# A change to a kernel

A Trainium2 kernel in raw Bass. Each change is traced through the code before it is run; then its result is given, and at the end why.

## The inputs

From the reference program:

~~~python
D_MODEL = 2048
BATCH = 1
SEQ = 256
DEPTH = 1
HEAD_DIM = 128
N_HEADS = D_MODEL // HEAD_DIM
N_FOX_HEADS = N_HEADS // 2
N_NSA_HEADS = N_HEADS - N_FOX_HEADS
NSA_GROUP = 4
NSA_KV_HEADS = N_NSA_HEADS // NSA_GROUP
D_MIX = (N_FOX_HEADS + N_NSA_HEADS) * HEAD_DIM
CMP_BLOCK = 32
CMP_STRIDE = 16
SLC_BLOCK = 64
SLC_TOPK = 16
WINDOW = 512
Q_BLOCK = 128
D_FF = -(-8 * D_MODEL // (3 * 256)) * 256
RMS_EPS = 1e-6
NEG_INF = -1e30
FORCE_SCORE = 1e9
FOX_W = N_FOX_HEADS * HEAD_DIM
NSA_W = N_NSA_HEADS * HEAD_DIM
KV_W = NSA_KV_HEADS * HEAD_DIM
IN_SPLITS = (FOX_W, FOX_W, FOX_W, N_FOX_HEADS, NSA_W, KV_W, KV_W, KV_W, KV_W, KV_W, KV_W, 3 * N_NSA_HEADS)
IN_WIDTH = sum(IN_SPLITS)
N_ATTN_HEADS = 8
ATTN_WIDTH = N_ATTN_HEADS * HEAD_DIM
N_CONV_GROUPS = 8
CONV_CH = N_CONV_GROUPS * HEAD_DIM
MIX_WIDTH = ATTN_WIDTH + CONV_CH
IN_COLS = 3 * ATTN_WIDTH + 2 * CONV_CH
CONV_K = 31
MOBA_BLOCK = 256
MOBA_TOPK = 3
Q_CHUNK = 128
N_MOD = 6
LN_EPS = 1e-5
NEG_INF_2 = -1e30
def setup_inputs(seed=0):
    out = dict(first_inputs(seed))
    for name, value in second_inputs(seed + 1).items():
        if name != "x":
            out[name + "_2"] = value
    return out
def setup_inputs(seed=0):
    import zlib
    import numpy as np
    out = dict(_drawn_inputs(seed))
    spreads = {}
    factors = {'attn_norm': 4.545,
     'fox_q_norm': 8.0,
     'fox_k_norm': 8.0,
     'nsa_q_norm': 8.0,
     'cmp_k_norm': 8.0,
     'slc_k_norm': 8.0,
     'win_k_norm': 8.0,
     'cmp_pos_k': 28.553,
     'cmp_pos_v': 7.786,
     'ffn_norm': 3.858,
     'mix_pre_g_2': 8.0,
     'mix_post_g_2': 181.127,
     'conv_b_2': 57.04,
     'conv_ln_g_2': 171.843,
     'conv_ln_b_2': 179.377,
     'ffn_pre_g_2': 182.105,
     'ffn_post_g_2': 200.0}
    for name, (base, spread) in spreads.items():
        noise = np.random.default_rng([zlib.crc32(name.encode()), seed]).standard_normal(out[name].shape)
        drawn = base * np.exp(spread * noise) if base else spread * noise
        out[name] = __import__('jax').numpy.asarray(drawn.astype(out[name].dtype))
    for name, factor in factors.items():
        out[name] = (out[name] * factor).astype(out[name].dtype)
    return out
~~~

## The kernel

This version passes the check below. Parts that the changes do not touch are left out, as marked.

~~~python
def build_two_blocks(nc, io, out):
    import concourse.bass as bass
    from concourse import mybir
    from contextlib import ExitStack
    import itertools
    F32, F32R = mybir.dt.float32, mybir.dt.float32r
    ACT = mybir.ActivationFunctionType
    ALU = mybir.AluOpType
    AX = mybir.AxisListType
    P = 128
    T, D = io["x"].shape[1], io["x"].shape[2]
    TT = T // P
# ... lines 13 to 18 left out
    CW = 512
# ... lines 20 to 38 left out
    def chunk(w, n0, st, prev=None, k0=0, nu=NU, n_step=0, ada=None, **more):
        c = dict(w=w, n0=n0, n_step=n_step, st=st, prev=prev, k0=k0, nu=nu, C=pos["C"], U=pos["U"],
                 R=pos["R"], ada=None, keep=pending.pop() if pending else None, **more)
        if ada is not None and ada["half"] == 1:
            pending.append(dict(kind=ada["kind"], dst=ada["dst"], row=ada["row"]))
# ... lines 44 to 61 left out
    prev = None
# ... lines 63 to 65 left out
        prev = cons
# ... lines 67 to 80 left out
    def ada_pair(kind, col, dst, step=0, n=1):
# ... lines 82 to 86 left out
        return [dict(kind=kind, col=col, dst=dst, blk=b, row=i, half=h, step=step) for h in range(2)]
    def out_pairs(w, dst, prev, ada, first):
        got = []
        for p in range(2):
            a = ada[p] or [None, None]
            for h in range(2):
# ... lines 93 to 96 left out
                prev = ("add", dst, n, *(("sum", 1) if dst == "x" else ("gated_copy", 3)))
        return got, prev
    HELD = 4
    S_OUT1, prev = out_pairs("w_out", "x", None,
                             [ada_pair("row", 4 * CW * 2, 0), ada_pair("row", 4 * CW * 2 + CW, CW)], "mix1")
    LAST_OUT1 = prev
    def ffn(tag, dst, ada_list, f, prev=None):
# ... lines 104 to 108 left out
        for g, n in enumerate(groups):
            def pair(j, trips, prev):
# ... lines 111 to 113 left out
                elif al:
                    blocks = [al.pop(0) for _ in range(min(trips, len(al)))]
# ... lines 116 to 124 left out
                if trips > 1:
                    for k, m in (("C", 2), ("U", 2 * NU), ("R", 2 * NU)):
                        pos[k] += m * (trips - 1)
                    if a[0]:
                        pos["A"] += 8 * (trips - 1)
                        pending[0]["row"] += trips - 1
                        pending[0]["dst"] += (trips - 1) * (4 if a[0]["kind"] == "col" else CW)
# ... lines 132 to 137 left out
            while j < n:
# ... lines 139 to 142 left out
                if trips > 1:
                    body, _ = pair(j, trips, nxt)
                    steps.append(dict(loop=trips, body=body))
                else:
                    body, _ = pair(j, 1, nxt)
# ... lines 148 to 152 left out
            for p in range(2):
# ... lines 154 to 157 left out
                for h in range(2):
# ... lines 159 to 161 left out
                    how = ("copy" if dst == "y" and g == 0 else "part", None)
                    if g == len(groups) - 1:
                        how = ("sum", 2) if dst == "x" else ("gated_sum", 5)
                    prev = ("add", dst, m, *how)
# ... lines 166 to 169 left out
    S_FFN1, LAST_FFN1 = ffn("", "x", col_blocks, 0, LAST_OUT1)
# ... lines 171 to 173 left out
    MOD_AT = next(c for c in S_FFN1 if "loop" not in c and c["ada"] and c["ada"]["row"] >= N_MOD)
# ... lines 175 to 179 left out
    prev = None
# ... lines 181 to 207 left out
        prev = cons
# ... lines 209 to 221 left out
    LAST_C = {"in1": C_IN1, "out1": S_OUT1[-1]["C"] + 1, "ffn1": S_FFN1[-1]["C"] + 1,
              "in2": S_IN2[-1]["C"] + 1, "out2": S_OUT2[-1]["C"] + 1, "ffn2": S_FFN2[-1]["C"] + 1}
    LAST_U = {"ffn1": S_FFN1[-1]["U"] + S_FFN1[-1]["nu"], "ffn2": S_FFN2[-1]["U"] + S_FFN2[-1]["nu"], "in1": U_IN1, "out2": S_OUT2[-1]["U"] + NU, "in2": S_IN2[-1]["U"] + NU}
    TAIL = S_FFN2[-1]
    assert TAIL["ada"] is None and TAIL["first"] is None
    BY_TILE = {S_FFN1[-1]["C"]: 1, S_OUT2[-1]["C"]: 2, TAIL["C"]: 3}
    HEADS = {S_IN1[0]["C"]: 0, S_IN2[0]["C"]: 2 * NU, S_FFN2[0]["C"]: 3 * NU}
    EARLY_HEAD = 3
    SQUARES = [(0, 0, q) for q in range(D // CW)]
# ... lines 231 to 233 left out
    SQ_AT = {key: n + 1 for n, key in enumerate(SQUARES)}
    TURNS = [c for _, c in IN1 if c[0] != "value"] + [c for _, c in IN2 if c[0] not in ("value", "keep_a")]
    NORMED = [c for _, c in IN1 if c[0] in ("normed", "kv")]
    consumer_of = {}
    def note(steps, last):
        for s in steps:
            for trip in range(s.get("loop", 1)):
                for c in s.get("body", [s]):
                    p = c["prev"]
                    C = c["C"] + 2 * trip
# ... lines 244 to 248 left out
    note(S_FFN1, LAST_FFN1)
# ... lines 250 to 253 left out
    for C in range(len(consumer_of)):
# ... lines 255 to 273 left out
    with top:
# ... lines 275 to 283 left out
        x_res = sb("x_res", [P, TT, D])
# ... lines 285 to 311 left out
        ident = sb("ident", [P, P])
# ... lines 313 to 409 left out
        y_acc = sb("y_acc", [P, TT, D], F32, Ds)
        gate_row2 = sb("gate_row2", [P, D], F32, Ds)
# ... lines 412 to 415 left out
        bank = [top.enter_context(nc.psum_tensor(f"bank{i}", [P, CW], F32)) for i in range(8)]
        def acc(C):
            return [bank[2 * (C % 2)], bank[2 * (C % 2) + 1]]
        TURN = [bank[4], bank[5]]
# ... lines 420 to 432 left out
        ss_act, ms_ready, std_ready, rstd_ready = (sem("ss_act"), sem("ms_ready"), sem("std_ready"),
# ... lines 434 to 436 left out
        y_gated, small_folded = sem("y_gated"), sem("small_folded")
# ... lines 438 to 478 left out
        def wait_read(eng, C, r=None):
            key, value = READ[C]
            eng.wait_ge(READ_SEM[key], at(value, r, 2))
# ... lines 482 to 500 left out
        def keep(eng, prev, t, put, done):
            kind = prev[0]
            src = TURN[t]
# ... lines 504 to 509 left out
            elif kind == "plain" and prev[1] == "kcvc":
                put(heads["kc"][:, :, cols_t], v(0, 2), 1.0)
                put(heads["vc"][:, :, cols_t], v(2, 4), 1.0).then_inc(done, 1)
            elif kind == "plain":
# ... lines 514 to 540 left out
        def _(sp):
            sp.dma_start(rows0[0:KD, :], ROWS0[0][0]).then_inc(gain_loaded, 16)
            for i, (n0, n1) in enumerate(zip(X_CUTS, X_CUTS[1:])):
                for t in range(TT):
                    sp.dma_start(x_res[:, t, n0:n1],
# ... lines 546 to 553 left out
            def load_params(i):
                for dst, src in params[3 * i:3 * i + 3]:
                    sp.dma_start(dst, src).then_inc(params_loaded, 16)
# ... lines 557 to 576 left out
            def load(c, r):
                for u in range(c["nu"]):
# ... lines 579 to 588 left out
                    ada_at = ADA_LATE if c is S_OUT2[0] else ADA_FIRST if c is S_FFN1[0] else ADA_AT
# ... lines 590 to 611 left out
            def load_out1(c, r):
# ... lines 613 to 616 left out
                elif c is S_OUT1[1]:
# ... lines 618 to 633 left out
            run(S_FFN1, sp, load)
# ... lines 635 to 638 left out
            sp.dma_start(gate_row2[:, :], io["ffn_post_g_2"][0].partition_broadcast(P)).then_inc(gate_loaded, 16)
            run(S_FFN2, sp, load)
            for h in range(2):
                sp.wait_ge(x_out, h + 1)
                sp.dma_start(out[0, 0:P, h * D // 2:(h + 1) * D // 2],
                             x_res[:, 0, h * D // 2:(h + 1) * D // 2]).then_inc(out_stored, 16)
            for n, (c0, c1) in enumerate(((0, 1024), (1024, 1536), (1536, D))):
                sp.wait_ge(x_out, 3 + n)
                sp.dma_start(out[0, P:T, c0:c1], x_res[:, 1, c0:c1]).then_inc(out_stored, 16)
            sp.wait_ge(out_stored, 16 * 5)
        @block.gpsimd
        def _(pool):
# ... lines 651 to 744 left out
                pool.wait_ge(ln_add, n + 1)
            for i in range(2, len(ROW_AT)):
                sum_row(i)
        @block.tensor
        def _(pe):
            pe.wait_ge(ident_made, 5)
            pe.wait_ge(gain_loaded, 16)
            pe.transpose(MISC[0][:, 0:KD], rows0[0:KD, :], ident[0:KD, 0:KD]).then_inc(gain_turned, 1)
            def turn_params():
                pe.wait_ge(gain_ready, 1)
                pe.wait_ge(params_loaded, 16 * N_PARAM)
                pe.transpose(MISC[0][:, 0:110], rows0[0:110, :], ident[0:110, 0:110])
                pe.transpose(MISC[0][:, 128:192], rows1[:, :], ident[0:64, 0:64])
                for g in range(CONV_G):
                    ins = pe.transpose(MISC[1][:, 32 * g:32 * g + CONV_K], conv_rows[:, g * P:(g + 1) * P],
                                       ident[0:CONV_K, 0:CONV_K])
                ins.then_inc(cols_turned, 1)
            def turn_x(i):
                j = i % NU
                if i < NU:
                    pe.wait_ge(x_loaded[j if j < 2 else j // 2 + 1], 32)
                else:
                    wait_read(pe, S_OUT1[j // 2]["C"])
                if i >= 2:
                    pe.wait_ge(act_hi_done, i - 1)
                    pe.wait_ge(act_lo_done, i - 1)
                for c in range(KPU):
                    k = KPU * j + c
                    for t in range(TT):
# ... lines 774 to 779 stand in the diff
                def after(u):
                    if u + 2 < NU:
                        turn_x(u + 2)
                gemm(c, None, lambda u: pe.wait_ge(act_hi_done, u + 1), after)
            def in1_gemm(c, r):
                if c is S_IN1[1]:
                    gemm(c, r, after=lambda u: turn_params() if u == 2 else None)
                elif c is S_IN1[3]:
                    gemm(c, r, after=small_gemm)
                elif c is S_IN1[SMALL_OUT + 2]:
                    gemm(c, r, after=lambda u: cum_gemm() if u == 6 else None)
                elif c is S_IN1[-2]:
                    gemm(c, r, after=key_blocks)
                elif c is S_IN1[-1]:
                    gemm(c, r, after=compressed_scores)
                else:
                    gemm(c, r)
            def out1_gemm(c, r):
                if c is S_OUT1[3]:
                    gemm(c, r, after=lambda u: turn_x(NU + u) if u < 6 else None)
                else:
                    gemm(c, r)
            def turn_raw(n, u):
                i = n * NU + u
                if u >= 2:
                    pe.wait_ge(full_ready, i - 2 * NU - 1)
                if u in (2, 3):
                    pe.wait_ge(act_hi_done, i - 1)
                if n == 3:
                    pe.wait_ge(x_new, TT * (KPU * u * P // CW + 1))
                for c in range(KPU):
                    k = KPU * u + c
                    for t in range(TT):
                        ins = pe.transpose(TURN[i % 2][:, (c * TT + t) * P:(c * TT + t + 1) * P],
                                           x_res[:, t, k * P:(k + 1) * P], ident[:, :])
                ins.then_inc(xn_turned, 1)
# ... lines 816 to 822 stand in the diff
                    for c_, t in itertools.product(range(KPU), range(TT)):
                        k = KPU * u + c_
                        ins = pe.matmul(TURN[u][:, (c_ * TT + t) * P:(c_ * TT + t + 1) * P],
                                        x_res[:, t, k * P:(k + 1) * P], ysb[:, 1, t * P:(t + 1) * P], start=True,
                                        stop=True)
                    ins.then_inc(xn_turned, 1)
                def after(u):
                    if u == 0:
                        pe.matmul(MISC[1][:, 0:T], ones[:, :], ysb[:, 1, 0:T], start=True, stop=True).then_inc(
                            rs_spread, 1)
                    if u + 2 < NU:
                        turn_raw(n, u + 2)
                gemm(c, None, lambda u: pe.wait_ge(act_hi_done, n * NU + u + 1), after)
            def small_gemm(u):
                if u == 0:
                    pe.wait_ge(ws_split, 1)
                    pe.wait_ge(cols_ready, 2)
                for kk in range(KPU):
                    k = KPU * u + kk
                    st = ws[:, k, :, :].rearrange("p s n -> p (s n)")
                    pe.matmul(MISC[0][0:2 * N_SMALL, 0:T], st, act_hi[:, k, :], start=(k == 0), stop=False)
                    ins = pe.matmul(MISC[0][0:2 * N_SMALL, 0:T], st, act_lo[:, k, :], start=False,
                                    stop=(k == KD - 1))
                if u == NU - 1:
                    ins.then_inc(small_mm, 1)
            def cum_gemm():
                pe.wait_ge(spread_made, 1)
                pe.wait_ge(small_out, 1)
# ... lines 851 to 857 left out
            def small_fold():
                pe.wait_ge(small_folded, 1)
                for t in range(TT):
                    for part in range(2):
                        ins = pe.matmul(MISC[0][:, t * N_SMALL:(t + 1) * N_SMALL],
                                        ysb[0:2 * N_SMALL, 0, t * P:(t + 1) * P],
                                        ident[0:2 * N_SMALL, part * N_SMALL:(part + 1) * N_SMALL],
                                        start=(part == 0), stop=(part == 1))
                ins.then_inc(small_mm, 1)
            def consume(prev, C, r):
                if prev is None or prev[0] in ("value", "keep_a", "add", "gate"):
                    return
                if prev[0] == "up":
# ... lines 871 to 874 left out
                    for t in range(TT):
                        for c in range(HPC):
                            ins = pe.transpose(TURN[t][:, c * P:(c + 1) * P], zsb[:, t, c * P:(c + 1) * P], ident[:, :])
# ... lines 878 to 888 left out
                for t in range(TT):
                    for c in range(k):
                        ins = pe.transpose(TURN[t][:, c * P:(c + 1) * P], ysb[:, t, c * P:(c + 1) * P], ident[:, :])
                ins.then_inc(turned, 1)
            def products(c, r, u, tiles):
                hi, lo = (act_hi, act_lo) if c["st"] == "act" else (mid_hi, mid_lo)
                A_, nu, U = acc(c["C"]), c["nu"], c["U"] + u
                s = U % SPLIT_SLOTS
                n = HEADS.get(c["C"])
                def part(a, w, stop=False):
                    for kk in range(KPU):
                        k = KPU * u + kk
                        for t in tiles:
                            ins = pe.matmul(A_[t][:, :], a[:, k, t * P:(t + 1) * P], w[:, s, kk, :],
# ... lines 903 to 912 left out
                for kk in range(KPU):
                    k = KPU * u + kk
                    for t in tiles:
                        h_, l_ = hi[:, k, t * P:(t + 1) * P], lo[:, k, t * P:(t + 1) * P]
                        pe.matmul(A_[t][:, :], h_, w_hi[:, s, kk, :], start=(k == 0), stop=False)
                        pe.matmul(A_[t][:, :], l_, w_hi[:, s, kk, :], start=False, stop=False)
                pe.wait_ge(lo_done, at(U + 1, r, 2 * nu))
                return part(hi, w_lo, stop=True)
            def gemm(c, r, before=lambda u: None, after=lambda u: None, units=None):
                C, nu = c["C"], c["nu"]
                by_tile = {TAIL["C"]: SPLIT_SLOTS}.get(C, 1) if C in BY_TILE else 0
                for u in units or range(nu):
# ... lines 925 to 940 left out
                    elif u == nu - by_tile:
# ... lines 942 to 968 left out
            def first_scores(j0):
                C = (C_IN1 if j0 == 0 else LAST_C["in2"])
# ... lines 971 to 976 left out
            def attend(j0, j1, probT, hook=lambda i: None):
                def turn(j):
# ... lines 979 to 981 left out
                    for c in range(3):
                        ins = pe.transpose(bank[j % 2][:, c * P:(c + 1) * P], prob_of(j)[:, c * P:(c + 1) * P],
                                           ident[:, :])
# ... lines 985 to 1010 left out
            def compress(c):
# ... lines 1012 to 1016 left out
                for j in range(c["nu"]):
                    U = c["U"] + j
# ... lines 1019 to 1027 left out
            def key_blocks(u):
# ... lines 1029 to 1033 left out
                if u == 6:
                    pe.wait_ge(kc_n, 1)
                    pe.transpose(MISC[1][:, 3 * HD:3 * HD + 64], kcn[:, :], ident[0:64, 0:64]).then_inc(kc_turned, 1)
# ... lines 1037 to 1057 left out
            def compressed(i):
                if i == 3:
                    pe.wait_ge(cmp_p, 1)
                    pe.wait_ge(vc_ready, 1)
                    for hh in range(2):
                        for t in range(TT):
                            src = cmp_prob[:, t * NSA_H + hh * 4:t * NSA_H + hh * 4 + 4, :].rearrange(
                                "p h n -> p (h n)")
                            ins = pe.transpose(MISC[0][:, (hh * TT + t) * P:(hh * TT + t + 1) * P], src, ident[:, :])
# ... lines 1067 to 1079 left out
            gemm(S_FFN1[0], None, lambda u: pe.wait_ge(act_lo_done, NU + u + 1),
                 lambda u: turn_x(NU + u + 4) if u in (2, 3) else None)
            run(S_FFN1[1:], pe, gemm)
# ... lines 1083 to 1104 left out
        def _(act):
# ... lines 1106 to 1110 left out
            def square(i, t, q, src):
                act.activation(ysb[:, 0, :], src, ACT.Square, accum_out=sq_sum[:, i, t, q:q + 1]).then_inc(ss_act, 1)
                act.wait_ge(ss_act, SQ_AT[i, t, q])
# ... lines 1114 to 1119 left out
            def last_square(prev, C, t):
                _, dst, q, how, i = prev
                if how == "gated_copy":
# ... lines 1123 to 1126 left out
                    square(i, t, q, acc(C - 1)[t][:, :])
                else:
                    if t == 0:
                        act.wait_ge(last_added, 1 if dst == "x" else 2)
                    else:
                        wait_read(act, C - 1)
                    d = x_res if dst == "x" else y_acc
                    square(i, t, q, d[:, t, q * CW:(q + 1) * CW])
            def first_split(c, n):
                def norm_hi(u):
# ... lines 1137 to 1141 left out
                    for cc in range(KPU):
                        k = KPU * u + cc
                        if u < 2:
                            ins = act.activation(act_hi[:, k, :], TURN[i % 2][:, cc * T:(cc + 1) * T], ACT.Identity,
# ... lines 1146 to 1156 left out
            def tile_hi(i):
                act.wait_ge(xn_turned, i + 1)
                for c in range(KPU):
                    k = KPU * (i % NU) + c
                    ins = act.activation(act_hi[:, k, :], TURN[i % 2][:, c * T:(c + 1) * T], ACT.Copy,
# ... lines 1162 to 1166 left out
            def in1_split(c, r):
# ... lines 1168 to 1170 left out
                def after(u):
# ... lines 1172 to 1177 left out
                    if c is S_IN1[0] and u in (5, 7) or c is S_IN1[1] and u in (0, 1):
                        q = {5: 0, 7: 1, 0: 2, 1: 3}[u]
                        act.wait_ge(x_loaded[q + 1], 32)
                        square(0, 0, q, x_res[:, 0, q * CW:(q + 1) * CW])
# ... lines 1182 to 1195 left out
                            blk_hi, 1)
                    if c is S_IN1[-2] and u == 4:
                        act.wait_ge(kc_summed, 1)
                        link(act.activation(kcn[:, :], MISC[1][0:64, 2 * HD:3 * HD], ACT.Square, accum_out=kc_ss[:, 0:1]))
                        act.activation(kc_ss[:, 1:2], kc_ss[:, 0:1], ACT.Sqrt, bias=consts[0:64, 0:1],
                                       scale=1.0 / HD).then_inc(kc_std, 1)
                split(c, r, before, after=after)
            def out1_split(c, r):
                split(c, r, after=lambda u: tile_hi(NU + u - 4) if c is S_OUT1[3] and u >= 4 else None)
            def ffn1_split(c):
                def after(u):
                    if u < 2:
                        tile_hi(NU + u + 4)
                    if u >= 6:
                        tile_hi(NU + u)
                    if u == 5:
                        root(1)
                        act.wait_ge(rstd_ready, 2)
                split(c, None, after=after)
            def pre(prev, C, r):
                if prev is None:
                    return
                A_, free = acc(C - 1), acc_free[(C - 1) % 2]
                kind = prev[0]
                if kind == "gate":
                    q = prev[1]
                    if q >= 1:
                        act.wait_ge(h_ready, at(2 * q, r, 2))
# ... lines 1224 to 1238 stand in the diff
                                             A_[t][:, :], ACT.Copy, scale=rstd[:, 0, t:t + 1] if prev[1] == "fv" else 1.0)
                        if t == TT - 1:
                            ins.then_inc(free, 1)
                elif kind == "keep_a":
                    if prev[1] >= 1:
                        act.wait_ge(glu_ready, 2 * prev[1])
                    for t in range(TT):
                        ins = act.activation(a_keep[:, t, :], A_[t][:, :], ACT.Copy)
                        if t == TT - 1:
                            ins.then_inc(free, 1)
                elif kind == "glu":
                    for t in range(TT):
                        act.activation(zsb[:, t, :], A_[t][:, :], ACT.Sigmoid).then_inc(glu_sig, 1)
                elif kind == "plain":
                    i = TURNS.index(prev)
                    if i >= 1:
                        act.wait_ge(turned, i)
                    for t in range(TT):
                        ins = act.activation(ysb[:, t, :], A_[t][:, :], ACT.Copy,
                                             scale=rstd[:, 0, t:t + 1] if prev[1] == "kcvc" else 1.0)
                        if t == TT - 1:
                            ins.then_inc(free, 1)
                elif kind in ("normed", "kv"):
                    k = HPC if kind == "normed" else NSA_G
                    m = NORMED.index(prev)
                    for t in range(TT):
                        if kind == "kv":
                            act.activation(vals["vs" if prev[1] == "ks" else "vw"][:, t, :, :].rearrange(
                                "p h d -> p (h d)"), A_[t][:, NSA_G * HD:], ACT.Copy, scale=rstd[:, 0, t:t + 1])
                        for h in range(k):
                            link(act.activation(zsb[:, t, h * HD:(h + 1) * HD], A_[t][:, h * HD:(h + 1) * HD],
                                                ACT.Square, scale=rstd[:, 0, t:t + 1],
                                                accum_out=head_ss[:, t * HPC + h:t * HPC + h + 1]))
                    if m >= 1:
# ... lines 1273 to 1278 stand in the diff
                if prev[0] == "up":
                    q = prev[1]
                    k0 = at(prev[2], r, 4)
                    for t in range(TT):
                        act.wait_ge(h_turned, at(2 * q + t + 1, r, 2))
                        act.activation(mid_hi[:, bass.ds(k0, 4), t * P:(t + 1) * P],
                                       TURN[t][:, :].rearrange("p (k t) -> p k t", t=P), ACT.Copy).then_inc(
                            mid_hi_done, 1)
                    return
                i = TURNS.index(prev)
                act.wait_ge(turned, i + 1)
                keep(act, prev, 0, lambda o, s, g: act.activation(o, s, ACT.Copy, scale=g), turn_out_a)
            def product(n):
                k, g = PRODUCTS[n]
                if n == 0 or g // 4 != PRODUCTS[n - 1][1] // 4:
                    act.wait_ge(turn_out_a, TURNS.index(("glu", g // 4)) + 1)
                    act.wait_ge(turn_out_d, TURNS.index(("glu", g // 4)) + 1)
                if n >= N_TMP:
                    act.wait_ge(conv_pool, adds_through(n - N_TMP))
                act.activation(conv_tmp[:, n % N_TMP, :], uT[:, g, k:k + T], ACT.Copy,
                               scale=conv_w_cols[:, g, k:k + 1]).then_inc(conv_prod, 1)
            def split(c, r, before=lambda u: None, units=None, after=lambda u: None):
                prods = list(c.get("products", []))
                for u in units or range(c["nu"]):
                    before(u)
                    R, U = c["R"] + u, c["U"] + u
                    if is_held(c, u):
                        act.wait_ge(held_loaded[u - (NU - HELD)], 16)
                    else:
                        act.wait_ge(raw_loaded[R % RAW_SLOTS], at(16 * (R // RAW_SLOTS + 1), r, 16 * 2 * c["nu"] // 4))
                    if U >= SPLIT_SLOTS:
                        act.wait_ge(parts_used, at(U - SPLIT_SLOTS + 1, r, 2 * c["nu"]))
                    act.activation(w_hi[:, U % SPLIT_SLOTS].rearrange("p k n -> p (k n)"),
                                   raw_of(c, u).rearrange("p k n -> p (k n)"), ACT.Copy).then_inc(hi_done, 1)
                    after(u)
                    for _ in range(-(-len(prods) // (c["nu"] - u))):
# ... lines 1315 to 1320 stand in the diff
                        for t in range(TT):
                            square(4, t, q, y_acc[:, t, q * CW:(q + 1) * CW])
                    if c is S_IN1[SMALL_OUT] and u == 6:
                        act.wait_ge(cols_ready, 2)
                        act.activation(c_act[:, :], cols[:, 64:64 + KD], ACT.Silu).then_inc(c_ready, 1)
                    if c is S_IN1[SMALL_OUT + 1] and u == 6:
                        act.wait_ge(lf_d, 1)
                        link(act.activation(lf[:, 2], lf[:, 1], ACT.Exp, scale=-1.0))
                        act.activation(lf[:, 3], lf[:, 2], ACT.Ln, bias=consts[:, 2:3]).then_inc(lf_a, 1)
                        act.activation(gate_e[:, :, :], small[:, :, FOX_H:], ACT.Exp, scale=-1.0).then_inc(gate_exp, 1)
                if u == c["nu"] - 1:
                    post(c["prev"], c["C"], r)
            def early_split(c, i, j1):
                if j1 - 3 <= i < j1 - 3 + EARLY:
                    split(c, None, units=[i - (j1 - 3)])
            def attend(j0, j1, probT, row_min, row_sum, hook=lambda i: None):
                for i in range(j0, j1 + 3):
                    if i < j1:
                        for t, c0, n in ((0, 0, P), (1, P, T)):
                            act.wait_ge(reduced, 2 * i + t + 1)
                            if i - j0 >= 2:
                                act.wait_ge(p_turned, i - 1)
                            act.activation(prob_of(i)[:, c0:c0 + n], cost_of(i)[:, c0:c0 + n], ACT.Exp,
                                           bias=row_min[:, i % 2, t:t + 1], scale=-1.0,
                                           accum_out=row_sum[:, i % 2, t:t + 1]).then_inc(exped, 1)
                    if j0 + 2 <= i < j1 + 2:
                        j = i - 2
                        act.wait_ge(p_turned, j + 1)
                        if j - j0 >= 2:
# ... lines 1350 to 1375 left out
            ffn1_split(S_FFN1[0])
            run(S_FFN1[1:], act, split)
# ... lines 1378 to 1419 left out
            for t in range(TT):
# ... lines 1421 to 1424 left out
                square(4, t, 3, y_acc[:, t, D - CW:D])
# ... lines 1426 to 1435 left out
        def _(dve):
# ... lines 1437 to 1441 left out
            def dot(t, q):
                cols_q = slice(q * CW, (q + 1) * CW)
                dve.tensor_tensor_reduce(zsb[:, 0, :], y_acc[:, t, cols_q], x_res[:, t, cols_q], 1.0, 0.0, ALU.mult,
                                         ALU.add, x_dot_y[:, t, q:q + 1]).then_inc(dot_done, 1)
                dve.wait_ge(dot_done, TT * q + t + 1)
            def mean_root(i):
                dve.wait_ge(ss_act, SQ_AT[i, 0 if i == 0 else TT - 1, D // CW - 1])
# ... lines 1449 to 1452 left out
            def first_split(c, n):
                def scale(u):
# ... lines 1455 to 1458 left out
                    for cc in range(KPU):
                        k = KPU * u + cc
                        if u < 2:
                            ins = dve.tensor_scalar(zsb[:, i % 2, cc * T:(cc + 1) * T],
                                                    TURN[i % 2][:, cc * T:(cc + 1) * T], norm_scale[:, n, k:k + 1],
                                                    None, ALU.mult)
                            continue
                        ins = dve.scalar_tensor_tensor(zsb[:, i % 2, cc * T:(cc + 1) * T],
                                                       TURN[i % 2][:, cc * T:(cc + 1) * T], norm_scale[:, n, k:k + 1],
# ... lines 1468 to 1479 left out
                for t in range(TT):
                    ins = dve.tensor_scalar(ysb[:, 1, t * P:(t + 1) * P], ident[:, :],
# ... lines 1482 to 1502 left out
            def tile_lo(i):
                dve.wait_ge(xn_turned, i + 1)
                dve.wait_ge(act_hi_done, i + 1)
                for c in range(KPU):
                    k = KPU * (i % NU) + c
                    ins = dve.scalar_tensor_tensor(act_lo[:, k, :], TURN[i % 2][:, c * T:(c + 1) * T],
# ... lines 1509 to 1533 left out
            def whole(kind):
                dst, tmp = ((kcn, vcn), (vcn, kcn))[kind]
                dve.wait_ge(parts_used, CMP[kind]["U"] + 4)
                link(dve.tensor_copy(tmp[:, :], MISC[1 - kind][0:64, HD:2 * HD]))
                return dve.tensor_tensor(dst[:, :], MISC[1 - kind][0:64, 0:HD], tmp[:, :], ALU.add)
            def in1_split(c, r):
# ... lines 1540 to 1542 left out
                def after(u):
                    if c is S_IN1[0] and u == 0:
                        tile_lo(u)
                    if c is S_IN1[0] and u in (5, 7) or c is S_IN1[1] and u in (0, 1):
                        q = {5: 0, 7: 1, 0: 2, 1: 3}[u]
                        x_q = x_res[:, 1, q * CW:(q + 1) * CW]
# ... lines 1549 to 1565 left out
                    if c is S_IN1[2] and u == 2:
                        link(dve.memset(pick[:, :, :], 0.0))
                        for g in range(NSA_G):
                            n0 = CMP_STRIDE * g
                            ins = dve.tensor_tensor(
                                pick[:, g, :].rearrange("p (q n) -> p q n", n=32)[:, :, 0:CMP_STRIDE],
                                ident[0:64, n0:n0 + CMP_STRIDE].unsqueeze(1).to_broadcast([64, 4, CMP_STRIDE]),
                                ident[0:64, 32 + n0:32 + n0 + CMP_STRIDE].unsqueeze(1).to_broadcast([64, 4, CMP_STRIDE]),
# ... lines 1574 to 1623 left out
            def pre(prev, C, r):
                if prev is None:
                    return
                A_, free = acc(C - 1), acc_free[(C - 1) % 2]
                kind = prev[0]
                if kind == "up":
                    q = prev[1]
                    dve.wait_ge(sig_ready, at(2 * q + 2, r, 2))
                    if q >= 1:
                        dve.wait_ge(h_turned, at(2 * q, r, 2))
                    for t in range(TT):
                        if q < FF // CW:
                            ins = dve.scalar_tensor_tensor(zsb[:, t, :], A_[t][:, :], rstd[:, 1, t:t + 1], ysb[:, t, :],
                                                           ALU.mult, ALU.mult)
                        else:
                            ins = dve.tensor_tensor(zsb[:, t, :], A_[t][:, :], ysb[:, t, :], ALU.mult)
                        ins.then_inc(h_ready, 1)
                    return
                if kind == "add":
                    _, dst, n, how, i = prev
                    d = x_res if dst == "x" else y_acc
                    cols_n = slice(n * CW, (n + 1) * CW)
                    for t in range(TT):
                        o = d[:, t, cols_n]
                        if how == "gated_copy":
                            dve.wait_ge(ss_act, SQ_AT[i, t, n])
                            ins = dve.tensor_tensor(o, A_[t][:, :], gate_row1[:, cols_n], ALU.mult)
                        elif how == "copy":
                            ins = dve.tensor_copy(o, A_[t][:, :])
                        else:
                            ins = dve.tensor_tensor(o, A_[t][:, :], o, ALU.add)
                        if t == TT - 1:
                            ins.then_inc(free, 1)
                    if how == "gated_copy":
# ... lines 1658 to 1668 stand in the diff
                    m, i = NORMED.index(prev), TURNS.index(prev)
                    dve.wait_ge(head_std_ready, m + 1)
                    dve.reciprocal(head_rstd[:, :], head_std[:, :]).then_inc(head_sq, 1)
                    dve.wait_ge(head_sq, m + 1)
                    per_head = head_rstd[:, :].rearrange("p (t h) -> p t h", t=TT)
                    link(dve.tensor_tensor(per_head, per_head, rstd[:, 0, :].unsqueeze(2).to_broadcast([P, TT, HPC]),
                                           ALU.mult))
                    if i >= 1:
                        dve.wait_ge(turned, i)
                    for t in range(TT):
                        ins = dve.tensor_tensor(
                            ysb[:, t, 0:k * HD].rearrange("p (h d) -> p h d", d=HD),
                            A_[t][:, 0:k * HD].rearrange("p (h d) -> p h d", d=HD),
                            head_rstd[:, t * HPC:t * HPC + k].unsqueeze(2).to_broadcast([P, k, HD]), ALU.mult)
                        if t == TT - 1:
                            ins.then_inc(free, 1)
                elif kind == "glu":
                    i = TURNS.index(prev)
                    dve.wait_ge(turned, i)
# ... lines 1688 to 1693 stand in the diff
                if prev[0] == "up":
                    q = prev[1]
                    k0 = at(prev[2], r, 4)
                    for t in range(TT):
                        dve.wait_ge(mid_hi_done, at(2 * q + t + 1, r, 2))
                        dve.tensor_tensor(mid_lo[:, bass.ds(k0, 4), t * P:(t + 1) * P],
                                          TURN[t][:, :].rearrange("p (k t) -> p k t", t=P),
                                          mid_hi[:, bass.ds(k0, 4), t * P:(t + 1) * P].bitcast(F32),
                                          ALU.subtract).then_inc(mid_lo_done, 1)
                    return
                dve.wait_ge(turned, TURNS.index(prev) + 1)
                keep(dve, prev, 1, lambda o, s, g: dve.tensor_scalar(o, s, g, None, ALU.mult), turn_out_d)
            conv_n, conv_at = [0], {}
            def conv_step(k, g):
                if k == 0:
                    dve.wait_ge(turn_out_a, TURNS.index(("glu", g // 4)) + 1)
                    dve.wait_ge(turn_out_d, TURNS.index(("glu", g // 4)) + 1)
                else:
                    dve.wait_ge(conv_dve, conv_at[g])
                conv_at[g] = conv_n[0] + 1
                src, wk = uT[:, g, k:k + T], conv_w_cols[:, g, k:k + 1]
                i = CONV_DVE.index(g)
                part = MISC[i // 2][:, (i % 2) * T:(i % 2 + 1) * T] if i < 4 else convT[:, g, :]
                if k == 0:
                    ins = dve.tensor_scalar(part, src, wk, cols[:, 86 + g:87 + g], ALU.mult, ALU.add)
                else:
                    o = part if k < CONV_K - 1 else convT[:, g, :]
                    ins = dve.scalar_tensor_tensor(o, src, wk, part, ALU.mult, ALU.add)
                ins.then_inc(conv_dve, 1)
                conv_n[0] += 1
            def ada_step(c, r, i):
# ... lines 1725 to 1727 left out
                for kk in range(KPU):
# ... lines 1729 to 1731 left out
                    if k == 0:
                        if a["kind"] == "col":
                            dve.wait_ge(ada_summed, 2)
                        elif a["row"] >= 1:
# ... lines 1736 to 1750 left out
            def ada_keep(a, r):
# ... lines 1752 to 1754 left out
                row = gate_row1 if a["kind"] == "row" else gate_row2
                o = row[:, bass.ds(at(a["dst"], r, CW), CW)]
# ... lines 1757 to 1768 left out
            def split(c, r, before=lambda u: None, after=lambda u: None, units=None):
                nu = c["nu"]
                conv = list(c.get("conv", []))
                for u in units or range(nu):
                    before(u)
                    R, U = c["R"] + u, c["U"] + u
# ... lines 1775 to 1782 left out
                    for _ in range(-(-len(conv) // (nu - u))):
# ... lines 1784 to 1787 left out
                    if c is S_FFN1[0]:
# ... lines 1789 to 1796 left out
                        ada_keep(c["keep"], r)
                    if c is S_IN1[SMALL_OUT + 1] and u == 3:
                        dve.wait_ge(small_mm, 2)
                        dve.tensor_tensor(small[:, :, :], MISC[0][:, 0:TT * N_SMALL].rearrange("p (t n) -> p t n", t=TT),
                                          rstd[:, 0, :].unsqueeze(2).to_broadcast([P, TT, N_SMALL]),
                                          ALU.mult).then_inc(small_out, 1)
                    if u == 3:
                        pre(c["prev"], c["C"], r)
                    if c is S_IN1[SMALL_OUT] and u == 3:
                        dve.wait_ge(small_mm, 1)
                        dve.tensor_copy(ysb[0:2 * N_SMALL, 0, 0:T], MISC[0][0:2 * N_SMALL, 0:T]).then_inc(
                            small_folded, 1)
                    if c is S_IN1[SMALL_OUT + 1] and u == 3:
                        dve.wait_ge(small_out, 1)
                        link(dve.tensor_tensor(lf[:, 0], small[:, :, 0:FOX_H],
                                               forget_bias[:, :].unsqueeze(1).to_broadcast([P, TT, FOX_H]), ALU.add))
                        dve.scalar_tensor_tensor(lf[:, 1], lf[:, 0], -1.0, lf[:, 0], ALU.mult, ALU.max).then_inc(lf_d, 1)
                        link(dve.tensor_scalar(lf[:, 4], lf[:, 0], 0.0, None, ALU.min))
                    if c is S_IN1[SMALL_OUT + 3] and u == 1:
                        dve.wait_ge(cum_summed, 1)
                        dve.tensor_copy(cumT[:, :, :].rearrange("p g t -> p (g t)"), MISC[0][:, :]).then_inc(
                            cum_copied, 1)
                    if c is S_IN1[SMALL_OUT + 2] and u == 1:
                        dve.wait_ge(lf_a, 1)
                        dve.tensor_tensor(lf[:, 5], lf[:, 3], lf[:, 4], ALU.subtract).then_inc(lf_d, 1)
                        dve.wait_ge(lf_d, 2)
                        dve.wait_ge(spread_zero, 1)
                        dve.tensor_copy(spread[:, :, :, :, 0], lf[:, 5].rearrange("p t (g a) -> p t g a", a=4)).then_inc(
                            spread_made, 1)
# ... lines 1826 to 1831 stand in the diff
                    ada_step(c, r, 3)
                post(c["prev"], c["C"], r)
            def early_split(c, i, j1):
                if j1 - 2 <= i < j1 - 2 + EARLY:
                    split(c, None, units=[i - (j1 - 2)])
            def attend(j0, j1, row_min, row_sum, row_inv, hook=lambda i: None):
                for i in range(j0, j1 + 4):
                    if i < j1:
                        b = JOBS[i]
                        tab = {"mask2": lambda: mask2[:, :], "alibi": lambda: alibi[:, b["h"], :],
                               "mask": lambda: None}[b["table"]]()
                        if b["decay"]:
                            dve.wait_ge(decay_made, b["h"] + 1)
                        dve.wait_ge(scored, i + 1)
                        if i - j0 >= 2:
                            dve.wait_ge(exped, 2 * (i - 1))
                        for t, c0, n in ((0, 0, P), (1, P, T)):
                            dve.tensor_tensor_reduce(cost_of(i)[:, c0:c0 + n], bank[2 + i % 2][:, c0:c0 + n],
                                                     (tab[:, T - n:T] if not b["decay"] else
                                                      near[:, b["h"], :] if t == 0 else tabs[:, b["h"], :]),
                                                     1.0, 3.0e38, ALU.add, ALU.min,
                                                     row_min[:, i % 2, t:t + 1]).then_inc(reduced, 1)
                    if j0 < i <= j1:
                        j = i - 1
                        b = JOBS[j]
                        dve.wait_ge(exped, 2 * j + 2)
                        link(dve.reciprocal(row_inv[:, j % 2, :], row_sum[:, j % 2, :]))
                        if b["gate"] is not None:
                            link(dve.tensor_tensor(row_inv[:, j % 2, :], row_inv[:, j % 2, :],
# ... lines 1861 to 1870 left out
            def last_add(prev, C, t):
                _, dst, q, how, i = prev
                A_, free = acc(C - 1), acc_free[(C - 1) % 2]
                if t == 0:
                    dve.wait_ge(half_done, BY_TILE[C - 1])
                else:
                    dve.wait_ge(parts_used, LAST_U["out2" if how == "gated_copy" else "ffn1" if dst == "x" else "ffn2"])
                if how == "gated_copy":
                    dve.wait_ge(ss_act, SQ_AT[i, t, q])
                d = x_res if dst == "x" else y_acc
                o = d[:, t, q * CW:(q + 1) * CW]
                if how == "gated_copy":
                    ins = dve.tensor_tensor(o, A_[t][:, :], gate_row1[:, q * CW:(q + 1) * CW], ALU.mult)
                else:
                    ins = dve.tensor_tensor(o, A_[t][:, :], o, ALU.add)
# ... lines 1886 to 1888 left out
                elif how == "gated_copy":
                    ins.then_inc(y_copied, 1)
                    dve.wait_ge(y_copied, 1)
                else:
                    ins.then_inc(last_added, 1)
                    dve.wait_ge(last_added, 1 if dst == "x" else 2)
            def gated_add(q):
                for t in range(TT):
                    cols_q = slice(q * CW, (q + 1) * CW)
                    dve.scalar_tensor_tensor(x_res[:, t, cols_q], y_acc[:, t, cols_q], rstd[:, 3, t:t + 1],
                                             x_res[:, t, cols_q], ALU.mult, ALU.add).then_inc(x_new, 1)
            def gated_out(t, c0, c1):
                dve.scalar_tensor_tensor(x_res[:, t, c0:c1], y_acc[:, t, c0:c1], rstd[:, 5, t:t + 1],
                                         x_res[:, t, c0:c1], ALU.mult, ALU.add).then_inc(x_out, 1)
            along, across = zsb[:, 0, 0:32], zsb[:, 0, 32:64]
            dve.memset(ident[:, :], 0.0).then_inc(ident_made, 1)
# ... lines 1905 to 1909 left out
            for q in range(4):
                quad = slice(32 * q, 32 * q + 32)
                dve.tensor_tensor(ident[quad, quad], along[quad, :], across[quad, :], ALU.is_equal).then_inc(ident_made, 1)
# ... lines 1913 to 1936 left out
            ffn1_split(S_FFN1[0])
            run(S_FFN1[1:], dve, split)
# ... lines 1939 to 1979 left out
            dve.wait_ge(ss_act, SQ_AT[3, 1, 3])
# ... lines 1981 to 1992 left out
            dve.wait_ge(ss_act, SQ_AT[4, 1, 3])
# ... lines 1994 to 2005 left out
            for t in range(TT):
                last_add(LAST_FFN2, LAST_C["ffn2"], t)
                dve.wait_ge(ss_act, SQ_AT[5, t, 3])
                dve.tensor_tensor(y_acc[:, t, q3], y_acc[:, t, q3], gate_row2[:, q3], ALU.mult).then_inc(y_gated, 1)
# ... lines 2010 to 2013 left out
                dve.wait_ge(y_gated, TT * (D // CW) - 1 + t)
# ... lines 2015 to 2042 left out
~~~

## The check

Each version is built for the chip and then run in the instruction-level simulator with its race detector on. The run must end, and the outputs must be finite and agree with the reference within bounds. A version can fail by a data race, a semaphore race, a deadlock, NaN or inf, wrong values, a read of memory that it has not written, or a refusal by the build. The simulator fills memory that was never written with NaN and refuses most reads of bytes that still belong to an earlier tile.

## Change 1, to the kernel above

~~~diff
--- before.py
+++ after.py
@@ -774,6 +774,9 @@
                         ins = pe.transpose(TURN[i % 2][:, (c * TT + t) * P:(c * TT + t + 1) * P],
                                            x_res[:, t, k * P:(k + 1) * P], ident[:, :])
                 ins.then_inc(xn_turned, 1)
+            def keep_busy(n):
+                for _ in range(n):
+                    pe.matmul(TURN[1][:, 0:P], ident[:, :], ident[:, :], start=True, stop=True)
             def early_gemm(c):
                 turn_x(0)
                 turn_x(1)
@@ -816,7 +819,9 @@
             def first_gemm(c, n):
                 if n == 2:
                     wait_read(pe, S_FFN1[-1]["C"])
+                    keep_busy(13)
                 else:
+                    keep_busy(20)
                     pe.wait_ge(x_new, TT)
                 pe.wait_ge(diag_made, n - 1)
                 for u in range(2):
@@ -1224,15 +1229,9 @@
                     for t in range(TT):
                         g = rstd[:, 1, t:t + 1] if q < FF // CW else 1.0
                         act.activation(ysb[:, t, :], A_[t][:, :], ACT.Silu, scale=g).then_inc(sig_ready, 1)
-                elif kind == "add" and prev[4] is not None:
-                    _, dst, n, how, i = prev
+                elif kind == "add" and prev[3] == "gated_copy":
                     for t in range(TT):
-                        if how == "gated_copy":
-                            square(i, t, n, A_[t][:, :])
-                        else:
-                            wait_read(act, C - 1)
-                            d = x_res if dst == "x" else y_acc
-                            square(i, t, n, d[:, t, n * CW:(n + 1) * CW])
+                        square(prev[4], t, prev[2], A_[t][:, :])
                 elif kind == "value":
                     for t in range(TT):
                         ins = act.activation(vals[prev[1]][:, t, prev[2]:prev[2] + HPC, :].rearrange("p h d -> p (h d)"),
@@ -1273,6 +1272,14 @@
                         act.wait_ge(head_sq, m)
                     act.activation(head_std[:, :], head_ss[:, :], ACT.Sqrt, bias=consts[:, 0:1],
                                    scale=1.0 / HD).then_inc(head_std_ready, 1)
+            def finished_squares(prev, C):
+                if prev is None or prev[0] != "add" or prev[4] is None or prev[3] == "gated_copy":
+                    return
+                _, dst, n, _, i = prev
+                wait_read(act, C - 1)
+                for t in range(TT):
+                    d = x_res if dst == "x" else y_acc
+                    square(i, t, n, d[:, t, n * CW:(n + 1) * CW])
             def post(prev, C, r):
                 if prev is None or prev[0] in ("value", "keep_a", "add", "gate"):
                     return
@@ -1315,6 +1322,8 @@
                         product(prods.pop(0))
                     if u == 3:
                         pre(c["prev"], c["C"], r)
+                    if u == (3 if c is S_FFN1[0] else 5):
+                        finished_squares(c["prev"], c["C"])
                     if u == 5 and c in S_OUT2[1:]:
                         wait_read(act, c["C"] - 1)
                         q = c["prev"][2]
@@ -1658,11 +1667,6 @@
                         wait_read(dve, C - 1)
                         for t in range(TT):
                             dot(t, n)
-                    if how == "gated_sum":
-                        for t in range(TT):
-                            dve.wait_ge(ss_act, SQ_AT[i, t, n])
-                            o = d[:, t, cols_n]
-                            dve.tensor_tensor(o, o, gate_row2[:, cols_n], ALU.mult).then_inc(y_gated, 1)
                     return
                 if kind in ("normed", "kv"):
                     k = HPC if kind == "normed" else NSA_G
@@ -1688,6 +1692,12 @@
                     for t in range(TT):
                         dve.wait_ge(glu_sig, 2 * prev[1] + t + 1)
                         dve.tensor_tensor(ysb[:, t, :], zsb[:, t, :], a_keep[:, t, :], ALU.mult).then_inc(glu_ready, 1)
+            def gate_sum(prev):
+                _, dst, n, how, i = prev
+                for t in range(TT):
+                    dve.wait_ge(ss_act, SQ_AT[i, t, n])
+                    o = y_acc[:, t, n * CW:(n + 1) * CW]
+                    dve.tensor_tensor(o, o, gate_row2[:, n * CW:(n + 1) * CW], ALU.mult).then_inc(y_gated, 1)
             def post(prev, C, r):
                 if prev is None or prev[0] in ("value", "keep_a", "add", "gate"):
                     return
@@ -1826,6 +1836,8 @@
                         dve.wait_ge(gate_exp, 1)
                         link(dve.tensor_scalar(gate_e[:, :, :], gate_e[:, :, :], 1.0, None, ALU.add))
                         dve.reciprocal(gates[:, :, :], gate_e[:, :, :]).then_inc(gates_ready, 1)
+                    if u == 5 and c["prev"] and c["prev"][0] == "add" and c["prev"][3] == "gated_sum":
+                        gate_sum(c["prev"])
                 if u < nu - 1:
                     return
                 if c["ada"] and nu < 7:
~~~

### Trace

1. The hunks, in order.
- PE gains `keep_busy(n)`: matmuls of `ident` by `ident` into `TURN[1][:, 0:P]` (bank 5), no increment.
- `first_gemm` calls it 13 times after `wait_read(pe, S_FFN1[-1]["C"])` for n = 2, and 20 times before `pe.wait_ge(x_new, TT)` for n = 3.
- ACT `pre` keeps only the gated_copy squares.
- New ACT `finished_squares`: `wait_read(act, C - 1)`, then squares of `x_res` or `y_acc`, writing `ysb[:, 0]`, `sq_sum` and `ss_act`.
- ACT `split` calls it at u = 5, or u = 3 for `S_FFN1[0]`.
- DVE `pre` loses the gated_sum multiply; new `gate_sum` holds it (`y_acc`, `gate_row2`, `y_gated`), called in DVE `split` at u = 5.

2. Are the `keep_busy` operands legal? The moving and stationary operands are `ident`, [128,128] in SBUF, and `small_fold` already feeds `ident` as moving operand with `ysb` as stationary. The output is 128 fp32 columns, 512 bytes, inside one 2 KiB bank. Each matmul has `start=True, stop=True`, so nothing accumulates. `ident` is still read by later transposes in `turn_raw`, so it is alive and written. Legal.

3. Does clearing bank 5's written bits harm an open group? The PSUM page of the Trainium skill says a starting matmul clears the bits of its bank in the quadrants it writes. The next uses of `TURN` here are `x_res` by diagonal matmuls, each `start=True, stop=True`, and transposes. No sum stays open in bank 5 across this point on the printed lines.

4. Does anyone still read bank 5 at n = 2? The last FFN readers are ACT's `mid_hi` copy and DVE's `mid_lo` subtraction from `TURN[t]`. The down gemms of FFN1 use `mid_hi, mid_lo` as stationary operands, so PE needs both finished before them (that exact wait is in omitted lines). Then `wait_read(pe, S_FFN1[-1]["C"])` waits for DVE's last add, which comes after its `mid_lo` work in queue order. ACT's copy precedes it through `dve.wait_ge(mid_hi_done, ...)`. Bank 5 is free.

5. At n = 3 the burst stands before the `x_new` wait. Which earlier readers of bank 5 could be live? Candidates are attention results of block 2, copied into `mid_hi`/`mid_lo`. PE has already issued all of `S_OUT2`'s gemms, which consume those tiles. Any copy from `TURN` producing them must have been awaited by PE. The attention and layer-norm lines are left out, so a `TURN` reader not feeding `out2` cannot be excluded by sight. The visible work waiting at that time is `last_add` on acc banks 0-3, `last_square` on acc banks or `y_acc`, `dot` on SBUF, and `gated_add` on SBUF. None touches bank 5. No conflict is shown.

6. Do the dummy writes collide with the real `TURN[1]` write? Both are on PE, and the PSUM page states matmuls start and complete in program order. The diagonal group for u = 1 overwrites columns 0:128 before `xn_turned` is incremented. Readers wait on that. The burst adds no increment, so no count shifts.

7. Does every step that used to square still reach the new call? With D = 2048, `S_OUT1` steps have nu = NU = 8 (KPU = 2, 16 k-tiles), so u = 5 exists. For the FFN, D_FF = 22·256 = 5632, which is 11 chunks of 512; a group of n chunks has 4n k-tiles and 2n units. The group list is left out. A final group of 3 gives nu = 6, whose last u is 5; a group of 4 gives 8. Only a last group of 2 or fewer would skip the call and starve `dve.wait_ge(ss_act, ...)`. The printed `if c["ada"] and nu < 7` and the loops' `pos` step of 2·NU fit groups giving 6 and 8, but do not prove it. The risk is left in the estimate.

8. Square order against `SQ_AT`. `S_OUT1[1]`, `[2]`, `[3]` square n = 0, 1, 2 at u = 5, and `S_FFN1[0]` squares n = 3 at u = 3. `ffn1_split` calls `root(1)` in `after(5)`, before the late call would run; the special case at 3 puts the sums ahead of it. In the last FFN groups n = 0, 1, 2 come inside steps and n = 3 in `last_square`. The gated_copy squares and the i = 4 block in `S_OUT2[1:]` are in different steps. The sequence is unchanged.

9. Can ACT and DVE lock at u = 5? ACT issues `w_hi` with `hi_done` for u = 5, then `wait_read(act, C - 1)`; DVE met that add at its u = 3. DVE then waits for `ss_act` in `gate_sum` after its u = 5 work, and ACT's squares need nothing more from DVE. For nu = 6 in `TAIL`, PE's by-tile ending needs hi and lo of unit 5; ACT's hi precedes the squares, and DVE's split code for the unit stands above the new call. `S_OUT1[3]` also runs `tile_hi(9)` in `after(5)`, which needs PE's `turn_x(9)`, gated on `READ[S_OUT1[0]]`. No cycle.

10. Are `x_res` and `y_acc` stable when squared later? Between u = 3 and u = 5 DVE adds nothing to column block n; the next step's add touches block n + 1. For ffn2 the only later writer of block n is `gate_sum`, behind `ss_act >= SQ_AT[i, t, n]`. The final step's `wait_ge(y_gated, TT * (D // CW) - 1 + t)` expects 7 then 8; three in-step gates give 6, the tail adds 1 each. It matches.

11. Who else uses `ysb[:, 0]`? DVE reads `ysb` for the "up" product at u = 3 of the first down step. The first add with squares is a step later, and its `wait_read` on DVE's add orders after that read. In `S_OUT1` the previous turns have fed the gemms. Later Silu writes are on ACT, and DVE's diagonal uses `ysb[:, 1]`. Each square also ends with `act.wait_ge(ss_act, ...)`, so successive ACT writes are ordered.

12. What lost its ordering when `wait_read` left ACT's u = 3? Between 3 and 5 ACT only splits weights into slots guarded by `raw_loaded` and `parts_used`. It reads no accumulator there, and `pre` with gated_copy never had that wait. Does `gate_sum` see its own engine's add finished? It waits on `ss_act`, raised after ACT awaited that add. Also `o` is the same slice of `y_acc`, and dst is "y" for every gated_sum.

13. Weighing: no fault is established. The riskiest new access is the burst into bank 5 before `x_new`, closed as far as visible by the out2 gemms having consumed the data copied from there and by `ins.then_inc(xn_turned, 1)` coming only after the real overwrite. Second is the u = 5 call for a short last group, which works for nu = 6. The forecast is a pass.

Verdict before the run: it passes the check (chance of passing: 80 in 100).

### Result

The version passed the check.

## Why change 1 passed

A near version deadlocked:

~~~text
DeadlockException: Deadlock detected!
simulate(): machine quiescent with 8 timeline(s) still parked — deadlock:
  Core 0: DVE waits for ACT, ACT waits for DVE.
  The program has branches, so an instruction said to be still to come may never run.
  Core 0: DVE is stuck at I-17903 (TensorReduce, kernel.py:1458): ss_act (Sem128) is 10 and must be >= 12. ACT I-14256 (Activation, kernel.py:1117) would add 1, but comes 2 instructions after I-14253, where ACT is stuck; 33 more instructions would add to it.
[cut]
~~~

From that version to this one:

~~~diff
--- before.py
+++ after.py
@@ -1323,5 +1323,5 @@
                     if u == 3:
                         pre(c["prev"], c["C"], r)
-                    if u == 5:
+                    if u == (3 if c is S_FFN1[0] else 5):
                         finished_squares(c["prev"], c["C"])
                     if u == 5 and c in S_OUT2[1:]:
~~~

The most fragile place is where the squares of the last out1 block run. `finished_squares` now carries them, and `S_FFN1[0]` has `LAST_OUT1` as its `prev`, so it squares block 3 for both tiles. In ACT's `split`, `after(u)` comes before that call, and `ffn1_split`'s `after(5)` runs `root(1)` and `act.wait_ge(rstd_ready, 2)`. The mean that this root needs waits on DVE for every square of statistic 1: 4 squares of statistic 0 on ACT plus 2·4 make `ss_act` 12.

The line `if u == (3 if c is S_FFN1[0] else 5):` issues the last two squares at unit 3, ahead of the root. At that point `wait_read` needs only DVE's add, also issued at its unit 3.

The near version called at unit 5 for every step, behind `after(5)`. Its message fits: DVE is stuck at I-17903 with `ss_act` 10 against 12, and the adding square I-14256 comes 2 instructions after I-14253, where ACT is stuck. I-14253 is likely inside `root(1)`; the cut message does not print its wait. The deciding rule comes from the code and the message: an engine cannot reach an increment queued behind its own wait for the result of that increment.

On a chip. No chip run of this version is shown, and a pass in the simulator leaves that open.

The trace in hindsight. The forecast was right. Step 8 decided it, putting the special case at 3 ahead of `root(1)`. Its words that the gated_copy squares and the i = 4 block "are in different steps" are false: both run in the same `S_OUT2[1:]` steps, at u = 3 and u = 5, and the new call returns for gated_copy. Step 12's "ACT only splits weights" is false: in `S_OUT1[3]` ACT also runs `tile_hi(8)` at u = 4 and `tile_hi(9)` at u = 5. Steps 4, 5, 7 and 9 leaned on left-out lines. The pass settles step 7's doubt, since a skipped square would have starved `ss_act`, and, for the simulator, step 5's doubt about a live reader of bank 5. Step 13 ranked bank 5 above the root placement.

To carry over. When work that raises a semaphore is moved later within an engine's unit loop, check each step's `after` hook for a wait whose result depends on that count, and compare the order of hook and moved call inside the same unit.
